# A change to a kernel

A Trainium2 kernel in raw Bass. Each change is traced through the code before it is run; then its result is given, and at the end why.

## The inputs

From the reference program:

~~~python
D_MODEL = 1024
BATCH = 1
SEQ = 512
DEPTH = 1
MEM_LEN = 256
HEAD_DIM = 64
CONV_CH = D_MODEL // 4
ATTN_HEADS = (3 * D_MODEL // 4) // HEAD_DIM
ATTN_WIDTH = ATTN_HEADS * HEAD_DIM
MIX_WIDTH = CONV_CH + ATTN_WIDTH
IN_WIDTH = 2 * CONV_CH + 3 * ATTN_WIDTH
CONV_KERNEL = 31
DILATED_BRANCHES = ((128, 1), (512, 4), (2048, 16))
ROPE_THETA = 10000.0
MEM_HEADS = 4
MEM_HEAD_DIM = D_MODEL // MEM_HEADS
N_GROUPS = 4
EXPERTS_PER_GROUP = 8
N_EXPERTS = N_GROUPS * EXPERTS_PER_GROUP
TOP_K = 2
EXPERT_FF = D_MODEL // 2
DISPATCH_BLOCK = 256
NORM_EPS = 1e-6
LN_EPS = 1e-5
N_HEADS_ATTN = 8
D_ATTN = N_HEADS_ATTN * HEAD_DIM
Q_BLOCK = 128
D_SSM = D_MODEL // 2
SSM_GROUP = 16
N_SSM_GROUPS = D_SSM // SSM_GROUP
SSM_STATE = 64
DT_MIN = 1e-3
DT_MAX = 1e-1
N_EXPERT_GROUPS = 4
N_EXPERTS_2 = N_EXPERT_GROUPS * EXPERTS_PER_GROUP
D_EXPERT = D_MODEL // 4
D_IN_PROJ = 3 * D_ATTN + N_HEADS_ATTN + D_SSM + 2 * D_MODEL
EPS = 1e-6
NEG_INF = -1e30
_drawn_inputs = setup_inputs
def setup_inputs(seed=0):
    out = dict(first_inputs(seed))
    for name, value in second_inputs(seed + 1).items():
        if name != "x":
            out[name + "_2"] = value
    return out
def setup_inputs(seed=0):
    import zlib
    import numpy as np
    out = dict(_drawn_inputs(seed))
    spreads = {}
    factors = {'xattn_norm_g': 4.065,
     'mem_norm_g': 3.891,
     'b_router': 5.224,
     'norm_mix_g_2': 3.472,
     'q_norm_g_2': 8.0,
     'k_norm_g_2': 6.496,
     'ssm_A_re_2': 64.0,
     'ssm_B_re_2': 3.155,
     'ssm_B_im_2': 3.254,
     'b_router_group_2': 28.421,
     'b_router_expert_2': 17.942,
     'b_group': 3.398,
     'norm_ffn_g_2': 5.241}
    for name, (base, spread) in spreads.items():
        noise = np.random.default_rng([zlib.crc32(name.encode()), seed]).standard_normal(out[name].shape)
        drawn = base * np.exp(spread * noise) if base else spread * noise
        out[name] = __import__('jax').numpy.asarray(drawn.astype(out[name].dtype))
    for name, factor in factors.items():
        out[name] = (out[name] * factor).astype(out[name].dtype)
    return out
~~~

## The kernel

This version passes the check below. Parts that the changes do not touch are left out, as marked.

~~~python
import math
from contextlib import ExitStack
import numpy as np
import concourse.bass as bass
from concourse import mybir
P = 128
F32 = mybir.dt.float32
I32 = mybir.dt.int32
ACT = mybir.ActivationFunctionType
ALU = mybir.AluOpType
AX = mybir.AxisListType.X
D = 1024
SEQ = 512
T = SEQ // P
KD = D // P
# ... lines 16 to 23 left out
NE = 32
NG = 4
EG = NE // NG
SLOT = 64
NOV = 16
NPAIR = NE // 2 + NOV // 2
FF1 = 512
FF2 = 256
# ... lines 32 to 38 left out
EXPERT_RING = 6
WORK = 12288
# ... lines 41 to 58 left out
for _name, _w in [
    ("ln_g", CONV), ("ln_b", CONV),
    ("down_g", NG), ("down_e", NE), ("iota_slot", P), ("iota_block", NOV + 1), ("iota_chunk", CH),
    ("first_row", NE), ("over_row", NE), ("over_step", SEQ // SLOT - 1), ("iota_over", NOV),
# ... lines 63 to 66 left out
def split_two_pi():
    c1 = 6.28125
    c2 = float(np.float32(int((TWO_PI - c1) * 2 ** 19)) / np.float32(2 ** 19))
    return c1, c2, TWO_PI - c1 - c2
def shared_semaphores():
    shared = {}
    total = {}
    for tag, tiles in (("n1", 4), ("n4", 2), ("nm", 4), ("n5", 0), ("n6", 0), ("n7", 0), ("n9", 0)):
        names = (("sumsq", tiles), ("var", 1), ("rstd", 1), ("xn", tiles), ("turned", KD))
        if not tiles:
            names = (("sumsq", 2 * T), ("var", T), ("rstd", T), ("xn", T), ("turned", T))
        for what, n in names:
            shared[f"{tag}_{what}"] = (f"norm_{what}", total.get(what, 0))
            total[what] = total.get(what, 0) + n
    counts = {}
    for tag, n in (("a1", HEADS * T), ("n5", 0), ("x5", MEM_HEADS * T), ("n6", 0), ("n7", 0), ("f2", 8 * T), ("n9", 0)):
        if not n:
            for what, family, m in (("added", "masked", T if tag == "n7" else 2 * T), ("xa", "probs", T),
                                    ("hd", "pT", T), ("ha", "out", 1 if tag == "n7" else T)):
                shared[f"{tag}_{what}"] = (f"attn_{family}", counts.get(family, 0))
                counts[family] = counts.get(family, 0) + m
            continue
        for what in ("scores", "masked", "probs", "turned", "pT", "rden", "pv", "out"):
            if tag == "x5" and what in ("masked", "rden"):
                continue
            shared[f"{tag}_{what}"] = (f"attn_{what}", counts.get(what, 0))
            counts[what] = counts.get(what, 0) + (KD if tag == "x5" and what in ("pv", "out") else n)
    for family, tags in (("sum", (("g1", 24), ("m4", 12), ("r3", 8), ("q5", 8), ("r5", 8), ("u", 4), ("glu", 4),
                                  ("fox", 12), ("mx", 32), ("r8", 8))),
                         ("out", (("g1", 24), ("m4", 12), ("fox", 12)))):
        base = 0
        for tag, n in tags:
            shared[f"{tag}_{family}"] = (f"dense_{family}", base)
            base += n
    for what, n in (("gexp", 2), ("gshift", 1), ("hmid", 16 * T), ("logits", T), ("onehot", T), ("ranks", T + 1),
                    ("slots", 3), ("table", 2), ("xinit", 16 * T), ("egate", 1), ("gtab", 1), ("gslot", 1)):
        shared[f"{what}9"] = (f"{what}6", n)
    shared["wr9_in"] = ("wr6_in", 16)
    for g in range(NG):
        shared[f"yadd9_{g}"] = (f"yadd6_{g}", 16 * EG)
    for what, family, first, n in (("lt", "sp_exp", 3, T), ("lsum", "k_done", 4, T), ("rowtok", "sp_ang", 1, 1),
                                   ("planned", "sp_tab", 1, 1)):
        shared[f"{what}6"] = (family, first)
        shared[f"{what}9"] = (family, first + n)
    for what, n in (("up", NE), ("silu", NE), ("hready", NE), ("hturned", NE), ("hTready", NE), ("ysum", NE),
                    ("yready", NE), ("xturned", NE // 2), ("xready", NE // 2)):
# ... lines 113 to 120 stand in the diff
    return shared
SHARED = shared_semaphores()
def recycled_semaphores():
    names = [f"over6_{what}" for what in ("turned", "xready", "up_0", "up_1", "upsum", "silu", "hready", "hturned",
# ... lines 125 to 133 stand in the diff
RECYCLED = recycled_semaphores()
def build(nc, a, out):
    es = ExitStack()
    with es:
        def sb(name, shape, dt=F32):
            return es.enter_context(nc.sbuf_tensor(name, shape, dt))
        sems = {}
        def S(name):
            name = RECYCLED.get(name, name)
            name = SHARED.get(name, (name, 0))[0]
            if name not in sems:
                sems[name] = es.enter_context(nc.semaphore(name))
            return sems[name]
        def since(name):
            return SHARED.get(name, (name, 0))[1]
# ... lines 149 to 157 stand in the diff
        ident = sb("ident", [P, P])
        junk = sb("junk", [P, D])
        junk2 = spare[:, 0:D]
        st = sb("st", [P, 64])
        halves = sb("halves", [P, 16])
# ... lines 163 to 166 left out
        class Area:
            def __init__(self, start=0):
                self.at = start
            def take(self, *shape):
                n = int(np.prod(shape))
                v = work[:, self.at:self.at + n]
                self.at += n
                assert self.at <= WORK, self.at
                if len(shape) == 2:
                    v = v.rearrange("p (a b) -> p a b", a=shape[0])
                if len(shape) == 3:
                    v = v.rearrange("p (a b c) -> p a b c", a=shape[0], b=shape[1])
# ... lines 179 to 219 left out
        place = {}
# ... lines 221 to 261 left out
        def norm_act(tag, src, width, tiles, dst, gain, at=0, eps=EPS):
            for t in range(tiles):
                nc.scalar.activation(junk[:, 0:width], src(t), ACT.Square,
                                     accum_out=st[:, at + t:at + t + 1]).then_inc(S(tag + "_sumsq"), 1)
# ... lines 266 to 271 left out
        def norm_dve(tag, src, width, tiles, mid, dst, gain, at=0, eps=EPS):
# ... lines 273 to 285 left out
        def norm_pool(tag, tiles, at=0):
# ... lines 287 to 337 left out
        def stage1_pe(pe):
# ... lines 339 to 341 left out
            for g in range(16 + 2):
                if g < 16:
# ... lines 344 to 350 left out
                    wv = weight(f"in{f // 4}")
# ... lines 352 to 387 left out
        def stage1_act(act):
            act.wait_ge(S("x_in"), 16)
# ... lines 390 to 397 left out
            act.wait_ge(S("angles"), 1)
            nc.scalar.activation(sin_t, sin_t, ACT.Sin)
            nc.scalar.activation(cos_t, cos_t, ACT.Sin).then_inc(S("sines"), 1)
            for g in range(24):
# ... lines 402 to 417 left out
                else:
# ... lines 419 to 421 left out
                    if g == 17:
                        act.wait_ge(S("conv_turned"), 1)
                        for i in range(2):
                            nc.scalar.copy(ctok[:, 2 * i:2 * i + 2, :],
                                           ps[:, 6 + i, :].rearrange("p (t n) -> p t n", t=2)).then_inc(S("ctok_in"), 1)
                    if g == 20:
                        act.wait_ge(S("ln_done"), 1)
                        nc.scalar.activation(junk2[:, 0:1024], ctok[:, :, :].rearrange("p t n -> p (t n)"),
                                             ACT.Sigmoid).then_inc(S("ln_sig"), 1)
            end_stage("act", act)
        def stage1_dve(dve):
# ... lines 433 to 440 left out
            dve.wait_ge(S("x_in"), 16)
# ... lines 442 to 447 left out
            dve.drain().then_inc(S("angles"), 1)
# ... lines 449 to 491 left out
            dve.wait_ge(S("ctok_in"), 2)
# ... lines 493 to 504 left out
            dve.tensor_tensor(ctok[:, :, :], ctok[:, :, :], rb("ln_b"), ALU.add).then_inc(S("ln_done"), 1)
            dve.wait_ge(S("ln_sig"), 1)
# ... lines 507 to 650 left out
        def mem_act(act):
            act.wait_ge(S("mem_in"), 16)
# ... lines 653 to 664 left out
        def mem_dve(dve):
            dve.wait_ge(S("mem_in"), 16)
# ... lines 667 to 696 left out
        def s5_scalars_act(act):
            nc.scalar.activation(sc[:, 0, :], col("log_dt", 0, SS), ACT.Exp).then_inc(S("sp_exp"), 1)
            act.wait_ge(S("sp_ra"), 1)
# ... lines 700 to 702 left out
            nc.scalar.activation(sc[:, 5:7, :], sc[:, 5:7, :], ACT.Sin).then_inc(S("sp_sin"), 1)
            act.wait_ge(S("sp_tab"), 1)
            nc.scalar.activation(tab_cs, tab_cs, ACT.Sin).then_inc(S("tab_sin"), 1)
        def s5_scalars_dve(dve):
# ... lines 707 to 712 left out
            dve.sem_inc(S("sp_ra"), 1)
# ... lines 714 to 745 left out
            dve.wait_ge(S("sp_sin"), 1)
# ... lines 747 to 886 left out
        def s5_turned_act(act, n):
# ... lines 888 to 891 left out
            nc.scalar.copy(junk[:, PAIR * (n % 2):PAIR * (n % 2) + PAIR], ps[:, 6, :]).then_inc(S("gt_out"), 1)
            act.wait_ge(S("gt_out"), n + 1)
            act.dma_start(Gm[:, PAIR * i:PAIR * i + PAIR], junk[:, PAIR * (n % 2):PAIR * (n % 2) + PAIR]).then_inc(
# ... lines 895 to 902 left out
        def xattn_pe(pe):
# ... lines 904 to 914 left out
            for i in range(NX + 2):
# ... lines 916 to 933 left out
                if 0 <= j < NX:
                    pe.wait_ge(S("x5_norm"), j + 1)
# ... lines 936 to 941 left out
        def xattn_act(act):
# ... lines 943 to 947 left out
            for i in range(NX + 2):
                if i < NX:
                    act.wait_ge(S("x5_max"), i + 1)
# ... lines 951 to 956 left out
                if i >= 2 and (i - 2) % T == T - 1:
                    h = (i - 2) // T
                    for e in range(2):
                        act.wait_ge(S("x5_pv"), since("x5_pv") + 2 * h + e + 1)
                        nc.scalar.copy(hT[:, 2 * h + e, :], ps[:, 4 + e, :]).then_inc(S("x5_out"), 1)
# ... lines 962 to 964 left out
        def xattn_dve(dve):
            end_stage("dve", dve)
            for i in range(NX + 2):
# ... lines 968 to 975 left out
                if i < NX:
                    dve.wait_ge(S("x5_scores"), since("x5_scores") + i + 1)
                    dve.tensor_reduce(nmax[:, i:i + 1], ps[:, i % 2, 0:MEM], AX, ALU.min).then_inc(S("x5_max"), 1)
                    dve.wait_ge(S("x5_probs"), since("x5_probs") + i + 1)
                    link("dve", dve, dve.reciprocal(rden[:, 16 + i:17 + i], den[:, i:i + 1]))
                    dve.tensor_scalar(pr(i)[:, 0:MEM], pr(i)[:, 0:MEM], rden[:, 16 + i:17 + i], None,
                                      ALU.mult).then_inc(S("x5_norm"), 1)
# ... lines 983 to 1002 left out
        RT = work[:, 9728:WORK]
# ... lines 1004 to 1094 left out
        def resnorm_act(r, n, gain, m=None):
# ... lines 1096 to 1111 left out
            for t in range(T):
# ... lines 1113 to 1118 left out
                if m:
                    act.wait_ge(S(f"{n}_xn"), since(f"{n}_xn") + t + 1)
                    act.wait_ge(S(f"{n}_xa"), since(f"{n}_xa") + t + 1)
                    act.dma_start(hmid[t * P:t * P + P, :], xn[:, t, :]).then_inc(S(f"hmid{m}"), 16)
                    if t < 3:
                        act.dma_start(acc(m)[t * P:t * P + P, :], x[:, t, :]).then_inc(S(f"xinit{m}"), 16)
# ... lines 1125 to 1127 left out
            if m:
# ... lines 1129 to 1132 left out
                act.dma_start(acc(m)[3 * P:SEQ, :], x[:, 3, :]).then_inc(S(f"xinit{m}"), 16)
# ... lines 1134 to 1221 left out
        def slots_dve(m):
# ... lines 1223 to 1227 left out
            L(dve.tensor_tensor(tok_of[:, :, :, :].rearrange("p t c e -> p t (c e)"),
                                E12[:, :, :, :].rearrange("p t c e -> p t (c e)"),
                                tokid[:, :].unsqueeze(2).to_broadcast([P, T, 2 * NE]), ALU.mult))
# ... lines 1231 to 1237 stand in the diff
                        S(f"dve_chain"), 1)
                    chain_n["dve"] += 1
                dve.wait_ge(S("dve_chain"), chain_n["dve"])
                L(dve.tensor_reduce(rk[:, t0:t1, :], late[:, t0:t1, :, :], AX, ALU.add))
                dve.tensor_tensor(A64[:, t0:t1, :, :].rearrange("p t c s -> p (t c) s"),
                                  st[:, 40 + 2 * t0:40 + 2 * t1].unsqueeze(2).to_broadcast([P, 2 * n, SLOT]),
                                  row("iota_slot")[:, 0:SLOT].unsqueeze(1).to_broadcast([P, 2 * n, SLOT]),
# ... lines 1245 to 1252 left out
        def gates_pe(m):
            pe = nc.tensor
            pe.wait_ge(S(f"egate{m}"), since(f"egate{m}") + 1)
            for t in range(T):
                for c in range(2):
                    for h in range(2):
# ... lines 1259 to 1282 stand in the diff
                link("dve", dve, i)
            sh = lambda n: [P, 8, n]
            if piece == 0:
# ... lines 1286 to 1292 left out
                L(dve.tensor_copy(late_rank[:, 0:3, :], ps[:, 7, 0:3 * NE].rearrange("p (t e) -> p t e", t=3)))
                L(dve.tensor_copy(late_rank[:, 3, :], ps[:, 4, 0:NE]))
                L(dve.tensor_copy(cnt[:, 0, :], ps[:, 5, 0:NE]))
# ... lines 1296 to 1303 left out
                dve.tensor_tensor(egate, E12[:, :, :, :].rearrange("p t c e -> p (t c) e"),
                                  gates[:, :].unsqueeze(2).to_broadcast(sh(NE)), ALU.mult).then_inc(S(f"egate{m}"), 1)
            elif piece == 1:
                L(dve.memset(cnt[:, 4, :], 1.0))
                L(dve.memset(rowtok[:, NPAIR:NPAIR + 1], SEQ))
                L(dve.memset(rowdst[:, NE + NOV:NE + NOV + 1], 2 * SEQ))
                steps = [P, NE, SEQ // SLOT - 1]
                L(dve.tensor_tensor(over, cnt[:, 0, :].unsqueeze(2).to_broadcast(steps),
                                    row("over_step").unsqueeze(1).to_broadcast(steps), ALU.is_gt))
                L(dve.tensor_reduce(cnt[:, 1, :].unsqueeze(2), over, AX, ALU.add))
                L(dve.tensor_tensor_scan(cnt[:, 2, :], cnt[:, 4, :], cnt[:, 1, :], 0.0, ALU.mult, ALU.add))
                L(dve.tensor_tensor(cnt[:, 3, :], cnt[:, 2, :], cnt[:, 1, :], ALU.subtract))
                L(dve.scalar_tensor_tensor(cnt[:, 3, :], cnt[:, 3, :], float(SLOT), row("over_row"), ALU.mult, ALU.add))
            elif piece == 2:
                full = [P, T, NE]
                L(dve.scalar_tensor_tensor(te, late_rank, float(SLOT), cnt[:, 3, :].unsqueeze(1).to_broadcast(full),
# ... lines 1320 to 1326 stand in the diff
                L(dve.tensor_scalar(dests[:, :, 2], dests[:, :, 0], -float(NE * SLOT), None, ALU.add))
                L(dve.tensor_tensor(Gb, dests[:, :, 2:3].to_broadcast(sh(NOV + 1)),
                                    row("iota_block").unsqueeze(1).to_broadcast(sh(NOV + 1)), ALU.is_ge))
                L(dve.tensor_tensor(Bb, Gb[:, :, 0:NOV], Gb[:, :, 1:NOV + 1], ALU.subtract))
                L(dve.tensor_reduce(dests[:, :, 1:2], Gb[:, :, 1:NOV + 1], AX, ALU.add))
                L(dve.scalar_tensor_tensor(dests[:, :, 3], dests[:, :, 1], -float(SLOT), dests[:, :, 2], ALU.mult, ALU.add))
            elif piece == 3:
                L(dve.tensor_tensor(Ab, dests[:, :, 3:4].to_broadcast(sh(SLOT)),
                                    row("iota_slot")[:, 0:SLOT].unsqueeze(1).to_broadcast(sh(SLOT)), ALU.is_equal))
                for t in range(T):
                    L(dve.tensor_scalar(Rb[:, 2 * t:2 * t + 2, 0:NOV], Bb[:, 2 * t:2 * t + 2, :], tokid[:, t:t + 1], None,
                                        ALU.mult))
                L(dve.tensor_tensor(Rb[:, :, NOV:2 * NOV], Bb, gates[:, :].unsqueeze(2).to_broadcast(sh(NOV)), ALU.mult))
                dve.sem_inc(S(f"slots{m}"), 1)
                bshape = [1, NOV, NE]
                L(dve.tensor_tensor(be_f[0:1, :, :], row("iota_over")[0:1, :].unsqueeze(2).to_broadcast(bshape),
                                    cnt[0:1, 2, :].unsqueeze(1).to_broadcast(bshape), ALU.is_ge))
                L(dve.tensor_reduce(Gb[0:1, 1, 0:NOV].unsqueeze(2), be_f[0:1, :, :], AX, ALU.add))
                L(dve.tensor_scalar(Gb[0:1, 1, 0:NOV], Gb[0:1, 1, 0:NOV], float(NE - 1), None, ALU.min))
                L(dve.tensor_copy(blk_e[0:1, 0:NOV], Gb[0:1, 1, 0:NOV]))
                L(dve.tensor_scalar(cnt[0:1, 5, 0:1], cnt[0:1, 2, NE - 1:NE], 0.5, 0.25, ALU.mult, ALU.add))
                L(dve.tensor_scalar(cnt[0:1, 5, 0:1], cnt[0:1, 5, 0:1], ROUND, None, ALU.add))
                L(dve.tensor_scalar(n_blk[0:1, 0:1], cnt[0:1, 5, 0:1], -ROUND, None, ALU.add))
            else:
                dve.wait_ge(S(f"table{m}"), since(f"table{m}") + 2)
                tab = ps[:, 5, 448:480]
                for h in range(2):
                    r = slice(64 * h, 64 * h + 64)
                    L(dve.tensor_scalar(rowtok[r, NE // 2:NPAIR], tab[r, 0:NOV].rearrange("p (j h) -> p h j", h=2)[:, h, :],
                                        float(SEQ), None, ALU.add))
                L(dve.tensor_scalar(rowdst[:, NE:NE + NOV], tab[:, 0:NOV], 2.0, col("row_half"), ALU.mult, ALU.add))
                L(dve.tensor_copy(gslot[:, NE:NE + NOV], tab[:, NOV:2 * NOV]))
                dve.sem_inc(S(f"planned{m}"), 1)
        def late_pe(m):
            pe = nc.tensor
            pe.wait_ge(S(f"slots{m}"), since(f"slots{m}") + 3)
            for c in range(8):
                for h in range(2):
                    last = nc.tensor.matmul(ps[64 * h:64 * h + 64, 5, 448:480], Ab[:, c, :], Rb[:, c, :], start=c == 0,
                                            stop=c == 7)
            last.then_inc(S(f"table{m}"), 1)
        def moe_route_pool(pool, m, w):
            after_stage(pool, STAGES_TO_MOE1 if m == 6 else STAGES_TO_MOE2)
            pool.dma_start(RT[:, 0:512], w).then_inc(S(f"wr{m}_in"), 16)
            resnorm_pool(f"n{m}")
        xg = work[:, 0:4 * D].rearrange("p (a n) -> p a n", a=4)
        xTb = work[:, 4 * D:6 * D].rearrange("p (a k s) -> p a k s", a=2, k=KD)
        yb = work[:, 6 * D:8 * D].rearrange("p (a n) -> p a n", a=4)
        gb = work[:, 8 * D:8 * D + 512].rearrange("p (a n) -> p a n", a=2)
        hb = work[:, 8 * D + 512:9 * D].rearrange("p (a n) -> p a n", a=2)
        hTb = work[:, 9 * D:9 * D + 512].rearrange("p (a c s) -> p a c s", a=2, c=2)
        turned_x = ps[:, 2:4, :].rearrange("p a (b s) -> p (a b) s", s=P)
        def expert(o):
            return o % NG * EG + o // NG
# ... lines 1381 to 1394 stand in the diff
        def turn_tile(src):
            for k in range(KD):
                last = nc.tensor.transpose(ps[:, 2 + k // 4, (k % 4) * P:(k % 4) * P + P], src[:, k * P:k * P + P],
                                           ident[:, :])
            return last
        def up_matmuls(bank, xT, up, ff):
            hw = ff // 2
            for k in range(KD):
                for hf in range(2):
                    last = nc.tensor.matmul(ps[64 * hf:64 * hf + 64, bank, 0:ff].rearrange("p (w n) -> p w n", w=2),
                                            xT[:, k, :], up[:, :, k * ff + hf * hw:k * ff + hf * hw + hw],
# ... lines 1406 to 1411 left out
        def down_matmuls(bank, hT_, down, ff):
            nch = ff // 2 // P
            for i in range(2 * nch):
                for hf in range(2):
                    last = nc.tensor.matmul(ps[64 * hf:64 * hf + 64, bank, :],
                                            hT_[:, i % nch, 64 * (i // nch):64 * (i // nch) + 64],
                                            down[:, i, hf * 512:hf * 512 + 512],
# ... lines 1419 to 1425 stand in the diff
                if j:
                    n("xready", j)
                turn_tile(xg[:, j % 4, :]).then_inc(S(f"xturned{m}"), 1)
            pe.sem_inc(S(f"over{m}_upsum"), 2)
            pe.sem_inc(S(f"over{m}_ysum"), 2)
            turn(0)
            for i in range(NE + lag):
                if i == 8:
                    late_pe(m)
                if i < NE:
                    g = 2 * (i % places)
                    pe.wait_ge(S(f"w{m}_{g}"), since(f"w{m}_{g}") + 32 * (i // places + 1))
                    n("xready", i // 2 + 1)
                    if i >= 2:
                        n("hready", i - 1)
                    up_matmuls(i % 2, xTb[:, i // 2 % 2, :, 64 * (i % 2):64 * (i % 2) + 64],
                               expert_views(ff, places, i)[0], ff).then_inc(S(f"up{m}"), 1)
                    if i == 0:
                        gates_pe(m)
                    if i % 2 == 0 and i // 2 + 1 < NE // 2:
                        turn(i // 2 + 1)
                j = i - 1
                if 0 <= j < NE:
                    n("hready", j + 1)
                    if j >= 2:
                        n("hTready", j - 1)
                    turn_h(4 + j % 2, hb[:, j % 2, 0:ff // 2], ff).then_inc(S(f"hturned{m}"), 1)
                j = i - lag
                if j >= 0:
                    g = 2 * (j % places) + 1
                    pe.wait_ge(S(f"w{m}_{g}"), since(f"w{m}_{g}") + 16 * (j // places + 1))
                    n("hTready", j + 1)
                    if j >= 2:
                        n("yready", j - 1)
                    if j == 1:
                        n("gslot", 1)
# ... lines 1462 to 1468 stand in the diff
                if i < NE:
                    n("up", i + 1)
                    if i >= 2:
                        n("hready", i - 1)
                    nc.scalar.activation(gb[:, i % 2, 0:hw], ps[:, i % 2, 0:hw], ACT.Silu).then_inc(S(f"silu{m}"), 1)
                if i == 0:
                    n("gtab", 1)
                    nc.scalar.copy(gslot[:, 0:NE], ps[:, 7, 0:NE]).then_inc(S(f"gslot{m}"), 1)
                    n("gslot", 1)
                j = i - lag
                if j >= 0:
                    n("ysum", j + 1)
                    if j >= 4:
                        act.wait_ge(S(f"yadd{m}_{j % 4}"), since(f"yadd{m}_{j % 4}") + 16 * (j // 4))
                    nc.scalar.activation(yb[:, j % 4, :], ps[:, 6 + j % 2, :], ACT.Identity,
                                         scale=gslot[:, expert(j):expert(j) + 1]).then_inc(S(f"yready{m}"), 1)
                    n("yready", j + 1)
                    e = j + places
                    if e < NE:
                        down = expert_views(ff, places, e)[1].rearrange("p (h c) n -> p h (c n)", h=2)
                        act.dma_start(down, w_down[0, expert(e)].rearrange("(h i c) n -> i h (c n)", h=2, c=hw // P)).then_inc(
                            S(f"w{m}_{2 * (e % places) + 1}"), 16)
        def moe_dve(dve, m, ff, gain, places):
            hw = ff // 2
            n = lambda what, v: dve.wait_ge(S(f"{what}{m}"), since(f"{what}{m}") + v)
            g0 = COLS[gain][0]
            def take_x(j):
                n("xturned", j + 1)
                if j >= 2:
                    n("up", 2 * j - 2)
                dve.tensor_tensor(xTb[:, j % 2, :, :], turned_x,
                                  cols[:, g0:g0 + KD].unsqueeze(2).to_broadcast([P, KD, P]), ALU.mult
                                  ).then_inc(S(f"xready{m}"), 1)
            late_dve(m, 0)
            take_x(0)
            for i in range(NE + 1):
                if i in (2, 3, 4):
                    late_dve(m, i - 1)
                if i < NE:
                    n("silu", i + 1)
                    if i >= 2:
                        n("hturned", i - 1)
                    dve.tensor_tensor(hb[:, i % 2, 0:hw], gb[:, i % 2, 0:hw], ps[:, i % 2, hw:ff], ALU.mult).then_inc(
                        S(f"hready{m}"), 1)
                    if i % 2 == 0 and i // 2 + 1 < NE // 2:
                        take_x(i // 2 + 1)
                j = i - 1
                if j >= 0:
                    n("hturned", j + 1)
                    if j == 9:
                        late_dve(m, 4)
                    if j >= 2:
                        n("ysum", j - 1)
                    dve.tensor_copy(hTb[:, j % 2, 0:hw // P, :],
                                    ps[:, 4 + j % 2, 0:hw].rearrange("p (c s) -> p c s", s=P)).then_inc(
                        S(f"hTready{m}"), 1)
        def moe_pool(pool, m):
            pool.wait_ge(S(f"rowtok{m}"), since(f"rowtok{m}") + 1)
            pool.wait_ge(S(f"hmid{m}"), since(f"hmid{m}") + 16 * T)
            def gather(j):
                if j >= 4:
                    pool.wait_ge(S(f"xturned{m}"), since(f"xturned{m}") + j - 3)
                pool.indirect_dma_start(out=xg[:, j % 4, :], out_offset=None, in_=hmid,
                                        in_offset=bass.IndirectOffsetOnAxis(ap=rowtok[:, j:j + 1], axis=0),
                                        bounds_check=SEQ - 1, oob_is_err=False).then_inc(S(f"xg{m}_{j % 4}"), 16)
            for j in range(4):
                gather(j)
            pool.wait_ge(S(f"xinit{m}"), since(f"xinit{m}") + 16 * T)
            for e in range(NE):
# ... lines 1538 to 1543 left out
                if e == NE - 4:
# ... lines 1545 to 1547 left out
                    add_rows(pool, m, rowdst[:, NE + NOV:NE + NOV + 1], yb[:, 0, :]).then_inc(S(f"over{m}_store"), 16)
# ... lines 1549 to 1555 left out
        def over_gather(pool, m, tokens):
            pool.indirect_dma_start(out=xg[:, 0, :], out_offset=None, in_=hmid,
                                    in_offset=bass.IndirectOffsetOnAxis(ap=tokens, axis=0),
                                    bounds_check=SEQ - 1, oob_is_err=False).then_inc(S(f"over{m}_x"), 16)
        def moe_sp(sp, m, wa, wb, wc, ff, places):
            nch = ff // 2 // P
            def load_up(e):
                up = expert_views(ff, places, e)[0]
                for w, dst in ((wa, up[:, 0, :]), (wb, up[:, 1, :])):
                    sp.dma_start(dst, w[0, expert(e)].rearrange("(p k) n -> p (k n)", p=P)).then_inc(
                        S(f"w{m}_{2 * (e % places)}"), 16)
            def load_down(e):
# ... lines 1568 to 1574 stand in the diff
                load_up(1)
                sp.wait_ge(S("w_used0"), since("w_used0") + 15)
                load_down(0)
                sp.wait_ge(S("w_used0"), since("w_used0") + 16)
                load_down(1)
            else:
                sp.wait_ge(S("w_used1"), since("w_used1") + 19)
                for e in range(2):
                    load_up(e)
                    load_down(e)
                sp.wait_ge(S("w_used1"), since("w_used1") + 21)
# ... lines 1586 to 1591 stand in the diff
        def over_pe(pe, m, ff, places):
            pe.wait_ge(S(f"planned{m}"), since(f"planned{m}") + 1)
            pairs = pe.value_load(n_blk[0:1, 0:1], min_val=0, max_val=NOV // 2)
            n = lambda what, v: pe.wait_ge(S(f"{what}{m}"), since(f"{what}{m}") + v)
            with pe.Fori(0, NOV // 2) as i:
                with pe.If(i < pairs):
                    n("xready", NE // 2)
                    pe.wait_ge(S(f"over{m}_x"), i * 16 + 16)
                    turn_tile(xg[:, 0, :]).then_inc(S(f"over{m}_turned"), 1)
                    for p in range(2):
                        b = i * 2 + p
                        n("hready", NE - 1 + p)
                        pe.wait_ge(S(f"over{m}_xready"), i + 1)
                        pe.wait_ge(S(f"over{m}_up_{p}"), i * 32 + 32)
                        up_matmuls(p, xTb[:, 0, :, 64 * p:64 * p + 64], expert_views(ff, places, NE - places + p)[0],
                                   ff).then_inc(S(f"over{m}_upsum"), 1)
                    for p in range(2):
                        b = i * 2 + p
                        n("hTready", NE - 1 + p)
                        pe.wait_ge(S(f"over{m}_hready"), b + 1)
                        turn_h(4 + p, hb[:, p, 0:ff // 2], ff).then_inc(S(f"over{m}_hturned"), 1)
                        n("yready", NE - 1 + p)
                        pe.wait_ge(S(f"over{m}_hTready"), b + 1)
                        pe.wait_ge(S(f"over{m}_down_{p}"), i * 16 + 16)
                        pe.wait_ge(S(f"over{m}_yready"), b + 1)
                        down_matmuls(6 + p, hTb[:, p, :, :], expert_views(ff, places, NE - places + p)[1],
                                     ff).then_inc(S(f"over{m}_ysum"), 1)
            end_stage("pe", pe)
        def over_act(act, m, ff):
            hw = ff // 2
            act.wait_ge(S(f"planned{m}"), since(f"planned{m}") + 1)
            pairs = act.value_load(n_blk[0:1, 0:1], min_val=0, max_val=NOV // 2)
            n = lambda what, v: act.wait_ge(S(f"{what}{m}"), since(f"{what}{m}") + v)
            act.sem_inc(S(f"over{m}_yready"), 2)
            with act.Fori(0, NOV // 2) as i:
# ... lines 1627 to 1705 left out
        def over_sp(sp, m, wa, wb, wc, ff, places):
            nch = ff // 2 // P
            sp.wait_ge(S(f"planned{m}"), since(f"planned{m}") + 1)
            pairs = sp.value_load(n_blk[0:1, 0:1], min_val=0, max_val=NOV // 2)
            n = lambda what, v: sp.wait_ge(S(f"{what}{m}"), since(f"{what}{m}") + v)
            with sp.Fori(0, NOV // 2) as i:
                with sp.If(i < pairs):
                    for p in range(2):
                        b = i * 2 + p
                        up, down = expert_views(ff, places, NE - places + p)
                        e = sp.value_load(blk_e[0:1, bass.ds(b, 1)], min_val=0, max_val=NE - 1)
                        n("up", NE - places + p + 1)
                        sp.wait_ge(S(f"over{m}_upsum"), b + 1)
                        for w, dst in ((wa, up[:, 0, :]), (wb, up[:, 1, :])):
                            sp.dma_start(dst, w[0, bass.ds(e, 1)].rearrange("o (p k) n -> p (o k n)", p=P)).then_inc(
                                S(f"over{m}_up_{p}"), 16)
                        n("ysum", NE - places + p + 1)
                        sp.wait_ge(S(f"over{m}_ysum"), b + 1)
                        sp.dma_start(down.rearrange("p (h c) n -> p h (c n)", h=2),
                                     wc[0, bass.ds(e, 1)].rearrange("o (h i c) n -> i (o h) (c n)", h=2, c=nch)
                                     ).then_inc(S(f"over{m}_down_{p}"), 16)
# ... lines 1727 to 1755 left out
        def entry_act(act):
# ... lines 1757 to 1761 left out
            def scale(t):
                act.wait_ge(S("n7_rstd"), since("n7_rstd") + t + 1)
                nc.scalar.activation(xn[:, t, 512:D], x[:, t, 512:D], ACT.Identity, scale=qn(t)).then_inc(S("n7_xa"), 1)
# ... lines 1765 to 1778 left out
        def entry_dve(dve):
            def L(i):
                link("dve", dve, i)
            def gained(t):
                dve.wait_ge(S(f"xback_{t}"), 16)
                dve.tensor_tensor(x[:, t, :], xn[:, t, :], final_g, ALU.mult).then_inc(S("n7_added"), 1)
            def variances(t):
                w1, w2 = st[:, 8 + 2 * t:9 + 2 * t], st[:, 9 + 2 * t:10 + 2 * t]
# ... lines 1787 to 1790 left out
                dve.tensor_scalar(w2, st[:, 4 + t:5 + t], 1.0 / D, st[:, 16 + t:17 + t], ALU.mult, ALU.add).then_inc(
                    S("n7_var"), 1)
            def scale(t):
                dve.wait_ge(S("n7_rstd"), since("n7_rstd") + t + 1)
                dve.tensor_scalar(xn[:, t, 0:512], x[:, t, 0:512], qn(t), None, ALU.mult).then_inc(S("n7_xn"), 1)
# ... lines 1796 to 1819 left out
        def s5_pe(pe):
# ... lines 1821 to 1833 left out
            accumulate(ps[0:H2, 4, :], [(wfv[:, k, :], hT[:, k, :]) for k in range(KD)]).then_inc(S("f_sum"), 1)
# ... lines 1835 to 1904 left out
        def s5_dve(dve):
# ... lines 1906 to 1908 left out
            dve.memset(Xs[:, :, :, 0:1], 0.0).then_inc(S("x_zero"), 1)
# ... lines 1910 to 1913 left out
            dve.wait_ge(S("x_zero"), 1)
# ... lines 1915 to 2020 left out
        def fox_in_act(act):
# ... lines 2022 to 2026 left out
            for g in range(12):
                act.wait_ge(S("fox_sum"), since("fox_sum") + g + 1)
                if g < 8:
                    if g >= 2:
                        act.wait_ge(S("fox_ss"), g - 1)
                    nc.scalar.activation(junk[:, (g % 2) * 512:(g % 2) * 512 + 512], ps[:, g, :], ACT.Square).then_inc(
# ... lines 2033 to 2180 left out
        def mix2_pe(pe):
            for f in range(KD):
                c, i = f // 4, f % 4
                for b, (nm, src, kt) in enumerate((("ga", hT, KD), ("gs", hT, KD), ("pa", oT, 4), ("ps", ysT, 4))):
# ... lines 2185 to 2226 left out
        def _(sp):
            sp.dma_start(x[:, :, :], a["x"][0].rearrange("(t p) n -> p t n", p=P)).then_inc(S("x_in"), 16)
            for dst, src in ((cols[:, :], a["cols"]), (rows[:, :], a["rows"].to_broadcast([P, NROW])),
                             (ident[:, :], a["ident"]), (mask1[:, :], a["mask1"]),
                             (tri[:, :], a["tri"]), (tokid[:, :], a["tokid"]),
# ... lines 2232 to 2241 stand in the diff
            for b in range(2):
                sp.wait_ge(S(f"g_out{b}"), 16 * SS // 2)
# ... lines 2244 to 2251 stand in the diff
            stage1_pe(pe)
            attn1_pe(pe)
            mem_pe(pe)
            mix_pe(pe)
            resnorm_pe("r3", "n5", lambda k: hT[:, k, :], ["w_out0", "w_out1"], 0)
# ... lines 2257 to 2264 stand in the diff
            entry_pe(pe)
            s5_pe(pe)
            glu_pe(pe)
            fox_in_pe(pe)
            fox_pe(pe)
# ... lines 2270 to 2277 stand in the diff
            act.dma_start(memx, a["mem"][0].rearrange("(t p) n -> p t n", p=P)).then_inc(S("mem_in"), 16)
            attn1_act(act)
            mem_act(act)
            norm_act("nm", o1, AW, T, lambda k: hT[:, k, :], mix_gain)
            end_stage("act", act)
# ... lines 2283 to 2289 stand in the diff
            glu_act(act)
            fox_in_act(act)
# ... lines 2292 to 2298 stand in the diff
            stage1_dve(dve)
            attn1_dve(dve)
            mem_dve(dve)
            norm_dve("nm", o1, AW, T, o1, lambda k: hT[:, k, :], mix_gain)
            end_stage("dve", dve)
            resnorm_dve("r3", "n5", "xattn_g")
# ... lines 2305 to 2311 stand in the diff
            glu_dve(dve)
            fox_in_dve(dve)
            fox_dve(dve)
# ... lines 2315 to 2321 stand in the diff
            pool.dma_start(wfv, a["w_in_2"][0][:, 1536:1544].rearrange("(k p) n -> p k n", p=P)).then_inc(S("wf_in"), 16)
            stage1_pool(pool)
            s5_matrices_pool(pool)
# ... lines 2325 to 2333 left out
def columns(v, n):
    return np.asarray(v, np.float32).reshape(n, P).T
def host_arrays(i):
    f = lambda n: np.asarray(i[n])
    cols = np.zeros((P, NCOL), np.float32)
# ... lines 2339 to 2343 left out
    put("moe_g", f("moe_norm_g")[0].reshape(P, KD))
# ... lines 2345 to 2349 left out
    put("ffn2_g", f("norm_ffn_g_2")[0].reshape(P, KD))
    put("qn_g", np.tile(f("q_norm_g_2")[0], 2).reshape(P, 1))
    put("kn_g", np.tile(f("k_norm_g_2")[0], 2).reshape(P, 1))
# ... lines 2353 to 2355 left out
    put("log_dt", columns(np.repeat(f("ssm_log_dt_2")[0], 64), SS))
    cols[0:H2, COLS["forget_b"][0]] = f("b_forget_2")[0]
    half = np.arange(P) % 32
    put("inv_freq", (1.0 / (10000.0 ** (half.astype(np.float32) * np.float32(2.0 / 64)))).astype(np.float32).reshape(P, 1))
    put("eye32", np.tile(np.eye(32, dtype=np.float32), (4, 1)))
    put("row_half", (2 * SEQ + (np.arange(P) >= SLOT)).astype(np.float32).reshape(P, 1))
    put("sum36", np.tile(np.eye(64, NG + NE, dtype=np.float32), (2, 1)))
    routers = {}
    for i_, (g, r) in enumerate((("group", "router"), ("router_group_2", "router_expert_2"))):
        cols[0:NG + NE, COLS[f"route_c{i_ + 1}"][0]] = np.concatenate([f(f"b_{g}")[0], f(f"b_{r}")[0]])
        padded = np.zeros((D, 64), np.float32)
# ... lines 2367 to 2369 left out
    rows = np.zeros((1, NROW), np.float32)
# ... lines 2371 to 2416 left out
~~~

## The check

Each version is built for the chip and then run in the instruction-level simulator with its race detector on. The run must end, and the outputs must be finite and agree with the reference within bounds. A version can fail by a data race, a semaphore race, a deadlock, NaN or inf, wrong values, a read of memory that it has not written, or a refusal by the build. The simulator fills memory that was never written with NaN and refuses most reads of bytes that still belong to an earlier tile.

## Change 1, to the kernel above

~~~diff
--- before.py
+++ after.py
@@ -113,8 +113,8 @@
         shared[f"{what}9"] = (f"{what}6", n)
     for q in range(4):
         shared[f"xg9_{q}"] = (f"xg6_{q}", 16 * NE // 2 // 4)
-    for i in range(4):
-        shared[f"w9_{i}"] = (f"w6_{i}", (16 if i % 2 else 32) * NE // 2)
+    for i in range(6):
+        shared[f"w9_{i}"] = (f"w6_{i}", (16 if i % 2 else 32) * len(range(i // 2, NE, 3)))
     for slot in range(RING):
         shared[f"w_landed1_{slot}"] = (f"w_landed0_{slot}", 16 * 16 // RING)
     shared["w_used1"] = ("w_used0", 16)
@@ -125,9 +125,9 @@
                                           "hTready", "down_0", "down_1", "ysum", "yready", "tokcol", "added")]
     taken = {name.replace("over6", "over9"): name for name in names}
     later = ("u_out", "f_out", "u_turned", "ut_act", "ut_dve", "v_sum", "s5_rot", "x_ready", "y_sum", "yst_out", "yt_sum",
-             "x_zero")
+             "x_zero", "w9_6", "w9_7", "w9_8", "w9_9", "w9_10", "w9_11")
     earlier = ("raw_ready", "rot_c_ready", "swapped", "swap_used", "rotated", "conv_tap", "conv_turned", "conv_done",
-               "ctok_in", "ln_done", "ln_sig", "angles")
+               "ctok_in", "ln_done", "ln_sig", "angles", "x_in", "mem_in", "sp_ra", "sp_sin", "x5_max", "x5_norm")
     assert len(later) == len(earlier)
     taken.update(zip(later, earlier))
     return taken
@@ -149,9 +149,10 @@
         ps = es.enter_context(nc.psum_tensor("ps", [P, 8, 512], F32))
         ring = sb("ring", [P, EXPERT_RING, KD * 512])
         spare = ring[:, RING:EXPERT_RING, :].rearrange("p a n -> p (a n)")
-        x = sb("x", [P, T, D])
-        hT = sb("hT", [P, KD, SEQ])
-        xn = sb("xn", [P, T, D])
+        kept = sb("kept", [P, 3 * T * D])
+        x = kept[:, 0:T * D].rearrange("p (t n) -> p t n", t=T)
+        hT = kept[:, T * D:2 * T * D].rearrange("p (k n) -> p k n", k=KD)
+        xn = kept[:, 2 * T * D:3 * T * D].rearrange("p (t n) -> p t n", t=T)
         work = sb("work", [P, WORK])
         cols = sb("cols", [P, NCOL])
         rows = sb("rows", [P, NROW])
@@ -1231,7 +1232,7 @@
             for t0, t1 in ((0, 3), (3, 4)):
                 n = t1 - t0
                 dve.wait_ge(S(f"ranks{m}"), since(f"ranks{m}") + t1)
-                late = hl(0, T, 2, NE)
+                late = hl(junk, 0, T, 2, NE)
                 rank = (ps[:, 7, 0:3 * NE] if t0 == 0 else ps[:, 4, 0:NE]).rearrange("p (t e) -> p t e", t=n)
                 for c in range(2):
                     dve.tensor_tensor(late[:, t0:t1, c, :], E12[:, t0:t1, c, :], rank, ALU.mult).then_inc(
@@ -1259,24 +1260,24 @@
                         last = nc.tensor.matmul(ps[64 * h:64 * h + 64, 7, 0:NE], A64[:, t, c, :], egate[:, 2 * t + c, :],
                                                 start=t == 0 and c == 0, stop=t == 3 and c == 1)
             last.then_inc(S(f"gtab{m}"), 1)
-        def hl(at, *shape):
-            v = hT[:, 2:KD, :].rearrange("p k n -> p (k n)")[:, at:at + int(np.prod(shape))]
+        def hl(base, at, *shape):
+            v = base[:, at:at + int(np.prod(shape))]
             if len(shape) == 2:
                 v = v.rearrange("p (a b) -> p a b", a=shape[0])
             if len(shape) == 3:
                 v = v.rearrange("p (a b c) -> p a b c", a=shape[0], b=shape[1])
             return v
-        late_rank = hl(256, T, NE)
-        egate = hl(384, 8, NE)
-        cnt = hl(640, 8, NE)
-        over = hl(896, NE, SEQ // SLOT - 1)
-        dests = hl(1120, 8, 4)
-        Gb = hl(1152, 8, NOV + 1)
-        Bb = hl(1288, 8, NOV)
-        Rb = hl(1416, 8, 2 * NOV)
-        Ab = hl(1672, 8, SLOT)
-        be_f = hl(2200, NOV, NE)
-        te = hl(2712, T, NE)
+        late_rank = hl(RT, 0, T, NE)
+        egate = hl(RT, 128, 8, NE)
+        cnt = hl(RT, 384, 8, NE)
+        Bb = hl(RT, 640, 8, NOV)
+        over = hl(RT, 1024, NE, SEQ // SLOT - 1)
+        Gb = hl(RT, 1248, 8, NOV + 1)
+        Rb = hl(RT, 1408, 8, 2 * NOV)
+        te = hl(RT, 1664, T, NE)
+        dests = hl(RT, 1792, 8, 4)
+        Ab = hl(junk, 0, 8, SLOT)
+        be_f = hl(junk, 512, NOV, NE)
         def late_dve(m, piece):
             dve = nc.vector
             def L(i):
@@ -1320,7 +1321,7 @@
                                            ALU.is_ge, ALU.mult))
                 L(dve.tensor_tensor(te, te, late_rank, ALU.add))
                 L(dve.tensor_tensor(te, te, row("first_row").unsqueeze(1).to_broadcast(full), ALU.add))
-                pick = hl(0, T, 2, NE)
+                pick = hl(junk, 0, T, 2, NE)
                 L(dve.tensor_tensor(pick, E12[:, :, :, :], te.unsqueeze(2).to_broadcast([P, T, 2, NE]), ALU.mult))
                 dv = dests[:, :, 0].rearrange("p (t c) -> p t c", c=2)
                 L(dve.tensor_reduce(dv, pick, AX, ALU.add))
@@ -1381,14 +1382,20 @@
         def step(eng):
             eng.sem_inc(S("steps"), 1)
         def expert_views(ff, places, e):
-            if places == 2:
-                up, down = (ring[:, 0:2, :], ring[:, 2, :]) if e % 2 == 0 else (ring[:, 4:6, :], ring[:, 3, :])
+            place = e % places
+            if places == 3 and place < 2:
+                up, down = (ring[:, 4:6, :], ring[:, 3, :]) if place else (ring[:, 0:2, :], ring[:, 2, :])
             else:
-                size = EXPERT_RING * KD * 512 // places
-                at = (e + 2) % places * size
-                wv = ring[:, :, :].rearrange("p a n -> p (a n)")[:, at:at + size]
-                up = wv[:, 0:2 * KD * ff].rearrange("p (w n) -> p w n", w=2)
-                down = wv[:, 2 * KD * ff:size]
+                size = 3 * KD * ff
+                in_ring = places * 2 // 3
+                if place < in_ring:
+                    at = (place + 2) % in_ring * size
+                    wv = ring[:, :, :].rearrange("p a n -> p (a n)")[:, at:at + size]
+                    up, down = wv[:, 0:2 * KD * ff], wv[:, 2 * KD * ff:size]
+                else:
+                    at = (places - 1 - place) * size
+                    up, down = kept[:, at + size - 2 * KD * ff:at + size], kept[:, at:at + size - 2 * KD * ff]
+                up = up.rearrange("p (w n) -> p w n", w=2)
             return up, down.rearrange("p (c n) -> p c n", n=D)
         def by_chunk(v, ff):
             return v.rearrange("p (i c) -> p c i", c=ff // 2 // P)
@@ -1419,7 +1426,7 @@
                                             start=i == 0, stop=i == 2 * nch - 1)
             return last
         def moe_pe(pe, m, ff, places):
-            lag = 1 if places == 2 else 2
+            lag = 1 if ff == FF1 else 2
             n = lambda what, v: pe.wait_ge(S(f"{what}{m}"), since(f"{what}{m}") + v)
             def turn(j):
                 pe.wait_ge(S(f"xg{m}_{j % 4}"), since(f"xg{m}_{j % 4}") + 16 * (j // 4 + 1))
@@ -1462,7 +1469,7 @@
                     down_matmuls(6 + j % 2, hTb[:, j % 2, :, :], expert_views(ff, places, j)[1], ff).then_inc(
                         S(f"ysum{m}"), 1)
         def moe_act(act, m, ff, places, w_down):
-            lag = 1 if places == 2 else 2
+            lag = 1 if ff == FF1 else 2
             hw = ff // 2
             n = lambda what, v: act.wait_ge(S(f"{what}{m}"), since(f"{what}{m}") + v)
             for i in range(NE + lag):
@@ -1568,7 +1575,7 @@
                 down = expert_views(ff, places, e)[1].rearrange("p (h c) n -> p h (c n)", h=2)
                 sp.dma_start(down, wc[0, expert(e)].rearrange("(h i c) n -> i h (c n)", h=2, c=nch)).then_inc(
                     S(f"w{m}_{2 * (e % places) + 1}"), 16)
-            if places == 2:
+            if places == 3:
                 sp.wait_ge(S("w_used0"), since("w_used0") + 14)
                 load_up(0)
                 sp.wait_ge(S("x5_pv"), since("x5_pv") + KD)
@@ -1586,6 +1593,14 @@
                 for e in range(2, 4):
                     load_up(e)
                     load_down(e)
+            sp.wait_ge(S(f"xg{m}_0"), since(f"xg{m}_0") + 16)
+            for e in range(places * 2 // 3, places):
+                load_up(e)
+                if places == 3:
+                    sp.wait_ge(S(f"xinit{m}"), since(f"xinit{m}") + 16 * T)
+                load_down(e)
+                if e == 4:
+                    sp.wait_ge(S(f"xinit{m}"), since(f"xinit{m}") + 16 * T)
             for e in range(places, NE):
                 sp.wait_ge(S(f"up{m}"), since(f"up{m}") + e - places + 1)
                 load_up(e)
@@ -2232,10 +2247,10 @@
                              (posi[:, :], a["positions"].unsqueeze(0).to_broadcast([P, SEQ]))):
                 sp.dma_start(dst, src).then_inc(S("par_in"), 16)
             load_part(sp, False)
-            moe_sp(sp, 6, a["w1"], a["w3"], a["w2"], FF1, 2)
+            moe_sp(sp, 6, a["w1"], a["w3"], a["w2"], FF1, 3)
             sp.wait_ge(S("planned6"), since("planned6") + 1)
             sp.dma_start(final_g, a["final_norm_g"].unsqueeze(0).to_broadcast([P, D])).then_inc(S("fg_in"), 16)
-            over_sp(sp, 6, a["w1"], a["w3"], a["w2"], FF1, 2)
+            over_sp(sp, 6, a["w1"], a["w3"], a["w2"], FF1, 3)
             sp.wait_ge(S("pool_over"), 1)
             for t in range(T):
                 sp.dma_start(xn[:, t, :], hres[t * P:t * P + P, :]).then_inc(S(f"xback_{t}"), 16)
@@ -2244,8 +2259,8 @@
                 sp.wait_ge(S(f"h_out{b}"), 16 * SS // 4)
             sp.wait_ge(S("t_out"), 16 * STEPS)
             load_part(sp, True)
-            moe_sp(sp, 9, a["w_expert_gate_2"], a["w_expert_up_2"], a["w_expert_down_2"], FF2, 4)
-            over_sp(sp, 9, a["w_expert_gate_2"], a["w_expert_up_2"], a["w_expert_down_2"], FF2, 4)
+            moe_sp(sp, 9, a["w_expert_gate_2"], a["w_expert_up_2"], a["w_expert_down_2"], FF2, 6)
+            over_sp(sp, 9, a["w_expert_gate_2"], a["w_expert_up_2"], a["w_expert_down_2"], FF2, 6)
         @block.tensor
         def _(pe):
             pe.wait_ge(S("par_in"), 16 * 7)
@@ -2257,8 +2272,8 @@
             xattn_pe(pe)
             resnorm_pe("r5", "n6", lambda k: hT[:, k, :], ["w_xo0", "w_xo1"], 0, 6)
             ranks_pe(6)
-            moe_pe(pe, 6, FF1, 2)
-            over_pe(pe, 6, FF1, 2)
+            moe_pe(pe, 6, FF1, 3)
+            over_pe(pe, 6, FF1, 3)
             pe.wait_ge(S("pool_over"), 1)
             for name in sorted(RECYCLED.values()):
                 pe.sem_clear(S(name))
@@ -2270,8 +2285,8 @@
             mix2_pe(pe)
             resnorm_pe("r8", "n9", lambda k: mixT[:, k, :], ["w_out_20", "w_out_21"], 1, 9)
             ranks_pe(9)
-            moe_pe(pe, 9, FF2, 4)
-            over_pe(pe, 9, FF2, 4)
+            moe_pe(pe, 9, FF2, 6)
+            over_pe(pe, 9, FF2, 6)
         @block.scalar
         def _(act):
             stage1_act(act)
@@ -2283,7 +2298,7 @@
             resnorm_act("r3", "n5", "xattn_g")
             xattn_act(act)
             resnorm_act("r5", "n6", "moe_g", 6)
-            moe_act(act, 6, FF1, 2, a["w2"])
+            moe_act(act, 6, FF1, 3, a["w2"])
             over_act(act, 6, FF1)
             entry_act(act)
             s5_act(act)
@@ -2292,7 +2307,7 @@
             fox_act(act)
             mix2_act(act)
             resnorm_act("r8", "n9", "ffn2_g", 9)
-            moe_act(act, 9, FF2, 4, a["w_expert_down_2"])
+            moe_act(act, 9, FF2, 6, a["w_expert_down_2"])
             over_act(act, 9, FF2)
         @block.vector
         def _(dve):
@@ -2305,7 +2320,7 @@
             xattn_dve(dve)
             resnorm_dve("r5", "n6", "moe_g", 6)
             slots_dve(6)
-            moe_dve(dve, 6, FF1, "moe_g", 2)
+            moe_dve(dve, 6, FF1, "moe_g", 3)
             over_dve(dve, 6, FF1, "moe_g")
             entry_dve(dve)
             s5_dve(dve)
@@ -2315,7 +2330,7 @@
             mix2_dve(dve)
             resnorm_dve("r8", "n9", "ffn2_g", 9)
             slots_dve(9)
-            moe_dve(dve, 9, FF2, "ffn2_g", 4)
+            moe_dve(dve, 9, FF2, "ffn2_g", 6)
             over_dve(dve, 9, FF2, "ffn2_g")
         @block.gpsimd
         def _(pool):
~~~

### Trace

1. The diff in order.
 - `w9_i` shares `w6_i` for six names, base `16|32 * len(range(i//2, NE, 3))`. `w9_6..11` recycle `x_in, mem_in, sp_ra, sp_sin, x5_max, x5_norm`.
 - `x`, `hT`, `xn` become views of one `kept` tensor.
 - `late` and `pick` move to `junk`. The late tables move from `hT[:, 2:KD]` to `RT`, except `Ab` and `be_f`, which go to `junk`.
 - `expert_views` gains places in `kept`. The lag now follows `ff`.
 - `moe_sp` gains loads for `range(places*2//3, places)` behind `xg{m}_0` and `xinit{m}`.
 - The callers pass 3 and 6 places.

2. Semaphore bases. With 3 places, experts 0,3..30 are 11 loads, 1,4..31 are 11, and 2,5..29 are 10. `len(range(0,32,3))`=11, `len(range(1,32,3))`=11, `len(range(2,32,3))`=10. Up is 32 each, giving 352, 352, 320. Down is 16 each, giving 176, 176, 160. The overflow loads count on `over6_*`, not on `w6_*`. The bases match.

3. Recycled names. `later` and `earlier` both have 18 entries, so the assert holds. `S("w9_6")` resolves to `x_in`. `since("w9_6")` is 0 because SHARED holds only `w9_0..5`. Could a clear meet a live wait? PE clears after `pool_over`. The printed waits on `x_in`, `mem_in`, `sp_sin`, `x5_max` and `x5_norm` sit in stages before MoE 6 on ACT, DVE and PE. The two `sp_` names belong to the S5 scalars, whose `sp_exp` family already precedes `lt6`, since `lt6` starts at 3. The next increments come from SP after `xg9_0`, which follows PE's second-half routing. Ordered on the printed lines.

4. Views, with `kept` 12288 columns: x 0..4095, hT 4096..8191, xn 8192..12287.
 - m=6, place 2: size 12288, at 0. Down is 0..4095 (x), up is 4096..12287 (hT and xn).
 - m=9, size 6144. Place 4 has at 6144, down 6144..8191, up 8192..12287. Place 5 has at 0, down 0..2047, up 2048..6143.
 - Ring places: in_ring=4 gives offsets 12288, 18432, 0, 6144 inside 24576. With 3 places, places 0 and 1 use slots 0..2 and 3..5.
 No two places overlap, and the shapes [P,2,8·ff] and [P, nch·2, D] hold.

5. Is x, hT or xn still being read when SP writes? `xg{m}_0` at +16 needs gather(0), which Pool issues after `rowtok{m}` and `hmid{m}` at 16*T. All four xn-to-hmid DMAs have then landed. `rowtok` follows the slots, which follow ranks and logits, so the router's reads of hT and the transposes of xn are over. For x, m=6 waits for all 64 of `xinit6` before `load_down(2)`. m=9 writes only xn and the hT tail for expert 4, then waits for `xinit9` before expert 5 touches x. The Trainium skill's DMA page says only the full count means landed, and these are full counts. Closed for the named uses.

6. Loop by hand, m=6. PE i=2 needs `w6_4`≥32 and j=2 needs `w6_5`≥16, both from the new SP block. SP e=3 waits `up6`≥1 and writes place 0, freed by expert 0. ACT at j=0 waits `ysum` 1 and loads down for expert 3. At i=16, place 1, the wait is 32*6=192 and the loads 1,4,7,10,13,16 are six. At i=31 the wait is 32*11. Does SP block on itself? `xg6_0` and `xinit6` need no expert weight, so there is no cycle. For m=9, i=5 waits `w9_10`≥32 from zero, and i=31 (place 1) waits for six loads, namely 1,7,13,19,25,31.

7. Overflow. m=6 uses experts 29 and 30, which are places 2 and 0. SP waits `up`≥30 and 31, and `ysum` likewise. Expert 31 sits in place 1, so 29 and 30 are the last owners. m=9 uses 26 and 27, places 2 and 3; 28..31 are places 4,5,0,1. PE, SP and the views agree.

8. Late tables in RT (work 9728..12287, 2560 columns): late_rank 0..127, egate 128..383, cnt 384..639, Bb 640..767, gap 768..1023, over 1024..1247, Gb 1248..1383, Rb 1408..1663, te 1664..1791, dests 1792..1823. These are disjoint, and `hTb` ends at work 9727. The router weights in RT 0..511 are consumed before ranks. Can table writes hit A64 while `gates_pe` reads it? `gates_pe` runs at PE i=0 before `hturned` 1; DVE waits `hturned` 1 in its i=1 trip, before `late_dve(1)` at i=2. So piece 1 and later are safe wherever A64 sits in RT. Piece 0 touches only columns 0..415 in the printed lines. E12 must survive to piece 2, and a 256-column gap fits it exactly; its definition is left out.

9. `junk` holds 1024 columns: `late`/`pick` 0..255, Ab 0..511, be_f 512..1023. `pick` is reduced through `L` before Ab is written on the same engine. PE reads Ab in `late_pe` after `slots` +3, and `table` +2 precedes `planned`. MoE ACT uses `gb`, `yb` and `gslot`, not `junk`. ACT's norm squares into `junk` precede the variance that the router depends on. No printed conflict.

10. Does anything else live in `hT` or `x` during MoE? The old `hl` skipped `hT[:, 0:2]`, 1024 columns, so a left-out view may sit there. `final_g` is loaded by SP after `planned6`, before `over_sp` reloads expert 29 into columns 4096..12287. If `final_g` or A64 lay in hT, the new place would collide. Both definitions are left out, so this stays open without a printed fault.

11. After MoE 6, SP refills xn behind `pool_over`. PE's weight reads reach Pool through ysum, yready and the row adds. `gained` then rewrites x after `xback`. Ordered.

12. SBUF: `kept` has the same 12288 columns as the three tensors it replaces. Semaphores: eight expert names become six plus reuse, so the count falls.

13. Weighing: the riskiest new access is SP's expert 2 load over hT, xn and x, closed by `xg6_0` +16 and `xinit6` +64. The remaining doubt is an unseen resident of hT, which would show as a race. The forecast is a pass.

Verdict before the run: it passes the check (chance of passing: 77 in 100).

### Result

The version passed the check. It also gave the right result on a Trainium2 chip.

## Why change 1 passed

A near version failed with a data race:

~~~text
RaceCondition: Single-core race (core 0)
WRITE(kept) without proper synchronization with prior op READ(kept) that updates xinit6 to 128, but this WRITE only waited on xinit6 >= 112. Both are SDMA packets (numbered per (queue, engine) ring, over the whole run, in the order their producers registered them): prior is packets on HWDGE queue of Activation (qActDynamicHW) engines 0,1,2,3,4,5,6,7,8,9,10,11,12,13,14,15 (#72 on engine 0); current is packets on HWDGE queue of SP (qSPDynamicHW) engines 0,1,2,3,4,5,6,7,8,9,10,11,12,13,14,15 (#136 on engine 0): different DMA queues, and nothing but a waited semaphore orders packets across queues. [cut]
[cut]
~~~

From that version to this one:

~~~diff
--- before.py
+++ after.py
@@ -1394,5 +1394,5 @@
                     up, down = wv[:, 0:2 * KD * ff], wv[:, 2 * KD * ff:size]
                 else:
-                    at = (place - in_ring) * size
+                    at = (places - 1 - place) * size
                     up, down = kept[:, at + size - 2 * KD * ff:at + size], kept[:, at:at + size - 2 * KD * ff]
                 up = up.rearrange("p (w n) -> p w n", w=2)
@@ -1597,7 +1597,9 @@
             for e in range(places * 2 // 3, places):
                 load_up(e)
-                if e == places * 2 // 3:
+                if places == 3:
                     sp.wait_ge(S(f"xinit{m}"), since(f"xinit{m}") + 16 * T)
                 load_down(e)
+                if e == 4:
+                    sp.wait_ge(S(f"xinit{m}"), since(f"xinit{m}") + 16 * T)
             for e in range(places, NE):
                 sp.wait_ge(S(f"up{m}"), since(f"up{m}") + e - places + 1)
~~~

The tight place is `x` during the second MoE. Its four tiles are columns 0..4095 of `kept`, and ACT's `xinit9` DMAs still read them while SP may already load weights. With `at = (places - 1 - place) * size`, expert 4 takes 6144..12287, which holds no `x`. Expert 5 takes 0..6143, and its loads follow the `if e == 4` wait for `xinit9`: base 64 plus 64, so 128. In the first MoE the single extra place puts its up weights at 4096..12287, and its down weights reach `x` only after the full `xinit6` wait.

The near version used `(place - in_ring) * size`, so expert 4's up weights covered 2048..6143, including `x` tiles 2 and 3. Its `load_up(4)` stood before the wait. The message says the write waited only for `xinit6 >= 112`, while the read brings it to 128. That value belongs to the second MoE, and the read is likely `acc(m)[3P:SEQ]` from `x[:, 3, :]`. The deciding rule comes from the message, and the Trainium skill's DMA page agrees: across queues only a waited semaphore orders transfers, and only the full count shows that a DMA is done.

The trace in hindsight. Steps 4 and 5 decided it: columns, then the `xinit9` wait before expert 5. Step 3 is false in "The next increments come from SP after `xg9_0`": expert 3 is loaded in `for e in range(2, 4)`, before that wait, so `w9_6` and `w9_7` first rise there; only `w9_8` to `w9_11` first rise after it. Step 10 is false in "`over_sp` reloads expert 29": the loop loads the expert named in `blk_e` into expert 29's place, which spans 0..12287 with its down weights. Steps 8 and 10 rested on left-out definitions (E12, A64, `final_g`), and step 8's fit of E12 into the gap was a guess. The simulator pass shows no conflict from them in the case run. Step 13 named the first MoE's load, while the near fault sat in the second.

To carry over. When weight buffers are laid over live activations, compute the columns of each load for every configuration, and check that each load touching a tensor still read by another queue's DMA follows a wait for that DMA's full count.
